# Recurrent time mixing, then a top-4 mixture of experts, 512 tokens

A Trainium2 kernel in raw Bass, and a series of changes to it. Each change is traced through the code, then its result is given.

The first half normalises four 128-token tiles, projects them, and runs a chunked recurrence over the four tiles with eight heads of 64 columns, then projects out, adds the input, normalises again and routes each token to four of 32 experts. The tensor engine writes the eight PSUM banks in `PS`, the scalar and vector engines evacuate them, and the sync queue loads tiles and weights into SBUF buffers that are reused from stage to stage. In each chunk `products` and `outputs` run on the tensor, scalar and vector engines, and `y_half` holds the sum of three products per head in banks 5 and 6. The second half, `experts`, splits each weight chunk and row block into a high and a low part and multiplies block by block. Within each half, named semaphores, whose counts grow with the chunk or block index, order the engines.

## The kernel

This version passes the check below. Parts that the changes do not touch are left out, as marked.

~~~python
from contextlib import ExitStack
import numpy as np
import concourse.bass as bass
from concourse import mybir
ACT = mybir.ActivationFunctionType
ALU = mybir.AluOpType
AX_X = mybir.AxisListType.X
F32 = mybir.dt.float32
F32R = mybir.dt.float32r
I32 = mybir.dt.int32
U32 = mybir.dt.uint32
P = 128
D = 1024
T = 512
NT = T // P
KD = D // P
SG = 512
NF = SG // P
H = 8
HD = 64
C = P
LEVELS = 6
E = 32
TOPK = 4
NOVF = (T * TOPK) // (P + 1)
NB = E + NOVF
NT1 = NB + 1
FE = 2 * D
LIMIT = 7.0
ALPHA = 1.702
DECAY = float(np.exp(-0.5))
RMS_EPS = 1e-5
LN_EPS = 1e-5
LNX_EPS = 64e-5
# ... lines 35 to 40 left out
CST, NCST = columns(("ident", P), ("tri", 2 * C), ("mask", 4 * C), ("below", P), ("lev1", P),
                    ("ones", P), ("ident64", HD), ("head", NF * H), ("iota_e", E), ("iota_b", NT1),
                    ("iota_r", P), ("tok", NT), ("half", H * NT), ("over", E + 1), ("part", 1))
VEC, NVEC = columns(("norm1", KD), ("mu_rkv", 3 * NF), ("mu_wag", 3 * KD), ("a0", NF),
# ... lines 45 to 81 left out
def program(nc, a):
    with ExitStack() as whole:
        sems = {}
        def sem(name):
            if name not in sems:
                sems[name] = whole.enter_context(nc.semaphore(name))
            return sems[name]
        def sb(stack, name, shape, dt=F32):
            return stack.enter_context(nc.sbuf_tensor(name, shape, dt))
        PS = whole.enter_context(nc.psum_tensor("PS", [P, 8, 512], F32))
# ... lines 92 to 102 left out
        xn_dram = nc.dram_tensor("xn_rows", [T, D], F32, kind="Internal").ap()
        h_dram = nc.dram_tensor("h_rows", [T, D], F32, kind="Internal").ap()
        y_dram = nc.dram_tensor("y_rows", [NB * P, D], F32, kind="Internal").ap()
# ... lines 106 to 113 left out
def first_half(nc, st, a, sem, sb, PS, ring, cst, tok_of_row, slot_of, gate_of,
# ... lines 115 to 200 left out
    N_ACT_USES = 30
    def hN(j):
        return kkT[:, :, :].rearrange("p a b -> p (a b)")[:, (j % 2) * D:(j % 2 + 1) * D] if j < 2 else \
            icT[:, :, :].rearrange("p a b -> p (a b)")[:, (j % 2) * D:(j % 2 + 1) * D]
    def xN(j):
        return sgN[:, :, :].rearrange("p a b -> p (a b)")[:, (j % 2) * D:(j % 2 + 1) * D] if j < 2 else \
            rT[:, :, :].rearrange("p a b -> p (a b)")[:, (j % 2) * D:(j % 2 + 1) * D]
# ... lines 208 to 219 left out
                    ("e0", 16), ("starts", E), ("et", NT1), ("fresh", NT1), ("boh", 16 * NT1), ("boh_tok", 16 * NT1), ("sm", 4), ("sr", 4)):
        r_at[name] = route[:, at:at + n]
        at += n
    assert at <= KD * (T + 1)
    idxu = gateT[:, 0:NT * 8].bitcast(U32)
    def y_half(q):
        return PS[:, 5, 0:NF * HD] if q == 0 else PS[:, 6, 0:NF * HD]
    AB_BANKS = (3, 7, 6, 5)
    def at(j, first=0):
        return bass.ds(j * C + first, C)
    def xs_view(j):
        return kkT[:, :, :].rearrange("p a b -> p (a b)")[:, (j % 2) * D:(j % 2 + 1) * D]
    def sq_view(n):
        return x_t[:, :, :].rearrange("p a b -> p (a b)")[:, n * SG:(n + 1) * SG]
    kkr_wide = sq_view
    r_at["begun"] = kT[:, :, :].rearrange("p a b -> p (a b)")[:, 0:NT1 * E]
    def xsq():
        return sgN[:, 0:2, :].rearrange("p a b -> p (a b)")
    def xsq2():
        return dT[:, :, :].rearrange("p a b -> p (a b)")
    block = st.enter_context(nc.Block())
    def f(n):
        return n.rearrange("p (f c) -> p f c", f=NF)
    @block.sync
    def _(sp):
        sp.dma_start(vec[:, :], a["vec"]).then_inc(sem("vec_in"), 16)
        for j in range(2):
            sp.dma_start(x_t[:, j, :], x_rows[j]).then_inc(sem(f"x_in{j}"), 16)
        sp.dma_start(cst[:, :], a["cst"]).then_inc(sem("cst_in"), 16)
        sp.dma_start(lora_w, a["lora_1"].rearrange("(k p) n -> p k n", p=P)).then_inc(sem("lora_in"), 16)
        sp.dma_start(lora_w2[:, :], a["lora_w2"]).then_inc(sem("lora2_in"), 16)
        sp.dma_start(lora_a2[HD:P, :], a["iclr_a2"][0]).then_inc(sem("lora2_in"), 16)
        sp.dma_start(lora_g2[:, :], a["gate_g2"][0]).then_inc(sem("lora2_in"), 16)
        for j in range(2, NT):
            sp.wait_ge(sem("xs_done"), j - 1)
            sp.dma_start(x_t[:, j % 2, :], x_rows[j]).then_inc(sem(f"x_in{j % 2}"), 16)
        for k in range(KD):
            sp.dma_start(w_uv[:, k, :], w_in[:, k, 0:2 * SG]).then_inc(sem("w_uv_in"), 16)
        for k in range(KD):
            sp.dma_start(w_rkv[:, k, :], w_in[:, k, 2 * SG:5 * SG]).then_inc(sem("w_rkv_in"), 16)
        sp.dma_start(lev[:, :], a["lev"]).then_inc(sem("lev_in"), 16)
        sp.wait_ge(sem("filled"), 10 + 2 * NF)
# ... lines 262 to 267 left out
        sp.wait_ge(sem("sgu_out"), NF)
        sp.dma_start(w_out, w_out_d).then_inc(sem("w_out_in"), 16)
        sp.wait_ge(sem("zeros"), 7)
        for b in range(E, NB):
# ... lines 272 to 274 left out
        for i, name in enumerate(("lnx_g", "lnx_b")):
            sp.dma_start(rows[:, i, :], a[name].broadcast_to([P, SG])).then_inc(sem("lnx_in"), 16)
        sp.dma_start(x_t[:, 0, :], x_rows[0]).then_inc(sem("x_in0"), 16)
        sp.wait_ge(sem("y"), NT)
        for q in range(2):
            sp.dma_start(bias_raw[q * E:(q + 1) * E, 0:FE], a["moe_b1"][0]).then_inc(sem("bias_in"), 16)
            sp.dma_start(bias_raw[q * E:(q + 1) * E, FE:FE + D], a["moe_b2"][0]).then_inc(sem("bias_in"), 16)
        sp.wait_ge(sem("y_gated"), NT)
        sp.dma_start(x_t[:, 1, :], x_rows[1]).then_inc(sem("x_in1"), 16)
        sp.wait_ge(sem("y_out"), NT)
        for k in range(6):
            sp.dma_start(ring[:, k, :], w1_rows[0, 0, k]).then_inc(sem(f"w_in{k}"), 16)
        for j in range(2, NT):
            sp.wait_ge(sem("h_done"), j - 1)
            sp.dma_start(x_t[:, j % 2, :], x_rows[j]).then_inc(sem(f"x_in{j % 2}"), 16)
        sp.wait_ge(sem("out_proj"), NT)
        for k in range(6, KD):
            sp.dma_start(ring[:, k, :], w1_rows[0, 0, k]).then_inc(sem(f"w_in{k}"), 16)
# ... lines 293 to 368 left out
    def _(pe):
# ... lines 370 to 411 left out
        def log_decays(before=None):
            if before is None:
                pe.wait_ge(sem("emptied"), N_ACT_USES - 4)
                sg = sgN[:, 0, :]
            else:
                pe.wait_ge(sem("sliced"), before * 3 + 1)
                pe.wait_ge(sem("pq_out"), before * 2 + 2)
                sg = sgt
            for n in range(NF):
                m = pe.matmul(PS[:, n // 2, (n % 2) * 2 * C:(n % 2 + 1) * 2 * C], sg[:, n * P:(n + 1) * P],
                              cst[:, CST["tri"]], start=True, stop=True, skip_group_check=True)
            m.then_inc(sem("cw"), 1)
# ... lines 424 to 460 left out
        def level(j, l):
            b = 2 << l
            for g in range(2):
                pe.wait_ge(sem("t_done"), j * 2 * (LEVELS + 1) + 2 * l + g + 1)
                if l:
                    pe.wait_ge(sem("z_done"), j * 2 * LEVELS + 2 * l + g - 1)
                for h in range(4):
                    even = tb[:, 4 * g + h, :].rearrange("p (n t b) -> p n t b", t=2, b=b)[:, :, 0, :]
                    m = pe.matmul(PS[:, 2 + g, h * HD:(h + 1) * HD], am[:, 4 * g + h, 0:C], even,
                                  start=True, stop=True, skip_group_check=True)
                m.then_inc(sem("z"), 1)
            for g in range(2):
                pe.wait_ge(sem("z_done"), j * 2 * LEVELS + 2 * l + g + 1)
                if l:
                    pe.wait_ge(sem("u_done"), j * 2 * LEVELS + 2 * (l - 1) + g + 1)
                for h in range(4):
                    m = pe.matmul(PS[:, 2 + g, 256 + h * HD:256 + (h + 1) * HD], ub[:, 4 * g + h, :],
                                  z_b[:, g * 256 + h * HD:g * 256 + (h + 1) * HD], start=True, stop=True,
                                  skip_group_check=True)
                m.then_inc(sem("x"), 1)
            for g in range(2):
                pe.wait_ge(sem("t_done"), j * 2 * (LEVELS + 1) + 2 * (l + 1) + g + 1)
                for h in range(4):
                    m = nc.tensor.transpose(PS[:, 4 + g, h * P:(h + 1) * P], tb[:, 4 * g + h, :], ident)
                m.then_inc(sem("u"), 1)
        def products(j, before=None):
# ... lines 487 to 536 left out
            pe.matmul(PS[:, 6, :], gateT[:, 0:C] if before is None else gsl[:, :], lora_g2[:, :],
                      start=True, stop=True).then_inc(sem("gate"), 1)
            pe.wait_ge(sem("am_done"), j * H + H)
            for h in range(H):
                m = pe.matmul(PS[:, 0, h * HD:(h + 1) * HD], am[:, h, 2 * C:3 * C], vNt[:, h * HD:(h + 1) * HD],
                              start=True, stop=True, skip_group_check=True)
            m.then_inc(sem("mv"), 1)
            turn_inverse(1)
            for l in range(2):
                level(j, l)
        def project_out(j):
            b = 2 * (j % 2)
            if j == 0:
                pe.wait_ge(sem("w_out_in"), 16)
                pe.wait_ge(sem("y_out"), NT - 1)
                pe.wait_ge(sem("pq_out"), 2 * NT)
            if j >= 2:
                pe.wait_ge(sem("h_done"), j - 1)
            if j == NT - 1:
                pe.wait_ge(sem("y_out"), NT)
            for n in range(2):
                for k in range(KD):
                    m = pe.matmul(PS[:, b + n, :], yT[:, k, j * P:(j + 1) * P], w_out[:, k, n * 512:(n + 1) * 512],
                                  start=(k == 0), stop=(k == KD - 1))
            m.then_inc(sem("out_proj"), 1)
        def outputs(j, last=False):
            for l in range(2, LEVELS):
                level(j, l)
            pe.wait_ge(sem("mv_out"), j + 1)
            for h in range(H):
                if h % 4 == 0:
                    pe.wait_ge(sem("u_done"), j * 2 * LEVELS + 2 * (LEVELS - 1) + h // 4 + 1)
                m = pe.matmul(PS[:, h // 4, (h % 4) * C:(h % 4 + 1) * C], ub[:, h, :], anv[:, h, :],
                              start=True, stop=True, skip_group_check=True)
                if h % 4 == 3:
                    m.then_inc(sem("pq"), 1)
            for n in range(NF):
                if n % 2 == 0:
                    pe.wait_ge(sem("pq_out"), j * 2 + n // 2 + 1)
                for bank_, width in ((2, C), (3, HD)):
                    for q in range(2):
                        p0, h = HD * q, 2 * n + q
                        rhs = am[:, h, C:2 * C] if bank_ == 2 else bN[:, h * HD:(h + 1) * HD]
                        m = pe.matmul(PS[p0:p0 + HD, bank_, n * width:(n + 1) * width], pq[:, h, 0:HD], rhs,
                                      start=True, stop=True, skip_group_check=True)
            m.then_inc(sem("gf"), 1)
            if not last:
                log_decays(j)
            else:
                project_out(0)
            pe.wait_ge(sem("gf_out"), j * 2 + 2)
            pe.wait_ge(sem("s0_ready"), j + 1)
            for n in range(NF if not last else 0):
                for part in range(3):
                    for q in range(2):
                        p0, h = HD * q, 2 * n + q
                        hv, nv = slice(h * HD, (h + 1) * HD), slice(n * HD, (n + 1) * HD)
                        lhs, rhs = ((bN[:, hv], pq[:, h, HD:2 * HD]), (kN[:, hv], vNt[:, hv]),
                                    (fT[p0:p0 + HD, nv], s0[p0:p0 + HD, nv]))[part]
                        m = pe.matmul(PS[p0:p0 + HD, 4, nv], lhs, rhs, start=(part == 0), stop=(part == 2), skip_group_check=True)
            if not last:
                m.then_inc(sem("state"), 1)
            pe.wait_ge(sem("gate_out"), j + 1)
            for h in range(H):
                n, p0, hv = h // 2, HD * (h % 2), slice(h * HD, (h + 1) * HD)
                yo = y_half(h % 2)[:, n * HD:(n + 1) * HD]
                pe.matmul(yo, am[:, h, C:2 * C], pq[:, h, HD:2 * HD], start=True, stop=False, skip_group_check=True)
                pe.matmul(yo, am[:, h, 3 * C:4 * C], vNt[:, hv], start=False, stop=False, skip_group_check=True)
                m = pe.matmul(yo, f(gT)[p0:p0 + HD, n, :], s0[p0:p0 + HD, n * HD:(n + 1) * HD],
                              start=False, stop=True, skip_group_check=True)
            m.then_inc(sem("y"), 1)
        def turn_y(j, bank=1):
            pe.wait_ge(sem("y_gated"), j + 1)
            for n in range(NF):
                m = nc.tensor.transpose(PS[:, bank, n * P:(n + 1) * P], y_b[:, n * P:(n + 1) * P], ident)
            m.then_inc(sem("y_turned"), 1)
        products(0)
        with pe.Fori(0, NT - 1) as j:
            outputs(j)
            products(j + 1, j)
            turn_y(j)
        outputs(NT - 1, last=True)
        def turn_xn(j):
            pe.wait_ge(sem("xn_done"), j + 1)
            if j:
                pe.wait_ge(sem("xnT_out"), j)
            for k in range(KD):
                m = nc.tensor.transpose(PS[:, 4 + k // 4, (k % 4) * P:(k % 4 + 1) * P], xN(j)[:, k * P:(k + 1) * P], ident)
            m.then_inc(sem("xn_turned"), 1)
        def logits(j):
            pe.wait_ge(sem("xnT_out"), j + 1)
            for k in range(KD):
                m = pe.matmul(PS[:, 7, j * E:(j + 1) * E], xnT[:, k, :], router_w[:, k, :],
                              start=(k == 0), stop=(k == KD - 1))
            m.then_inc(sem("logits"), 1)
        project_out(1)
        turn_y(NT - 1, bank=6)
        turn_xn(0)
        project_out(2)
        pe.wait_ge(sem("router_in"), 32)
        logits(0)
        turn_xn(1)
        project_out(3)
        logits(1)
        for j in range(2, NT):
            turn_xn(j)
            logits(j)
        pe.wait_ge(sem("mask_m"), 1)
        mm = r_at["m"].rearrange("p (j e) -> p j e", j=NT)
        for j in range(NT):
            for i in range(j):
                pe.matmul(PS[:, 0, j * E:(j + 1) * E], ones, mm[:, i, :], start=(i == 0), stop=False)
            pe.matmul(PS[:, 0, j * E:(j + 1) * E], cst[:, CST["below"]], mm[:, j, :], start=(j == 0), stop=True)
# ... lines 650 to 652 left out
        pe.wait_ge(sem("ovf_b"), 1)
        pe.matmul(PS[:, 2, 0:E + 1], r_at["ovfB"][0:E, :], cst[0:E, CST["over"]], start=True, stop=True).then_inc(sem("ovf_sum"), 1)
        pe.wait_ge(sem("onehots"), 1)
        boh_tok = r_at["boh_tok"].rearrange("p (i b) -> p i b", i=16)
        for i in range(16):
            m = pe.matmul(PS[:, 3, 0:NT1], roh[:, i, :], boh_tok[:, i, :], start=(i == 0), stop=(i == 15))
        m.then_inc(sem("tok_table"), 1)
    @block.scalar
    def _(act):
        for j in range(NT):
            act.wait_ge(sem(f"x_in{j % 2}"), 16 * (j // 2 + 1))
            if j:
                act.wait_ge(sem("sumsq"), j)
            nc.scalar.activation(xsq(), x_t[:, j % 2, :], ACT.Square, accum_out=ss[:, j:j + 1]).then_inc(sem("sumsq"), 1)
        use = [0]
        def filled():
            act.wait_ge(sem("filled"), use[0] + 1)
            u = use[0]
            use[0] += 1
            return PS[:, u % 6, :]
# ... lines 673 to 676 left out
        for n in range(NF):
            nc.scalar.activation(icT[:, n, :], filled(), ACT.Sigmoid, bias=v("a0", 1, n)).then_inc(sem("emptied"), 1)
        for j in range(NT):
            nc.scalar.activation(sgN[:, j, :], filled(), ACT.Sigmoid).then_inc(sem("emptied"), 1)
# ... lines 681 to 684 left out
        for i in (1, 0, 2):
            for n in range(NF):
                nc.scalar.activation(pT[i][:, n, 1:T + 1], filled(), ACT.Copy).then_inc(sem("emptied"), 1)
        def exps(j, first=False):
            if not first:
                act.wait_ge(sem("prep"), j * 5)
# ... lines 691 to 697 left out
        def level(j, l):
            for g in range(2):
                act.wait_ge(sem("z"), j * 2 * LEVELS + 2 * l + g + 1)
                nc.scalar.activation(z_b[:, g * 256:(g + 1) * 256], PS[:, 2 + g, 0:256], ACT.Copy).then_inc(sem("z_done"), 1)
            for g in range(2):
                act.wait_ge(sem("u"), j * 2 * LEVELS + 2 * l + g + 1)
                nc.scalar.activation(ub[:, 4 * g:4 * g + 4, :].rearrange("p h t -> p (h t)"), PS[:, 4 + g, :], ACT.Copy).then_inc(sem("u_done"), 1)
        def products(j):
            act.wait_ge(sem("v_turned"), j + 1)
            act.wait_ge(sem("bonus_read"), j + 1)
            nc.scalar.activation(vNt, PS[:, 4, :], ACT.Copy).then_inc(sem("turned_out"), 1)
            for i, (dst, b) in enumerate(((anv[:, :, 0:HD], 2), (bN, 0), (kN, 1))):
                act.wait_ge(sem("turned"), j * 3 + i + 1)
                src = PS[:, b, :]
                if i == 0:
                    src = src.rearrange("p (h d) -> p h d", h=H)
                nc.scalar.activation(dst, src, ACT.Copy).then_inc(sem("turned_out"), 1)
            act.wait_ge(sem("mv"), j + 1)
            nc.scalar.activation(anv[:, :, HD:2 * HD], PS[:, 0, :].rearrange("p (h d) -> p h d", h=H), ACT.Copy).then_inc(sem("mv_out"), 1)
            for l in range(2):
                level(j, l)
        def outputs(j, last=False):
            for l in range(2, LEVELS):
                level(j, l)
                if l == 3:
                    act.wait_ge(sem("gate"), j + 1)
                    nc.scalar.activation(g_sb[:, :], PS[:, 6, :], ACT.Copy).then_inc(sem("gate_out"), 1)
            for i in range(2):
                act.wait_ge(sem("pq"), j * 2 + i + 1)
                nc.scalar.activation(pq[:, 4 * i:4 * i + 4, :].rearrange("p h t -> p (h t)"), PS[:, i, :], ACT.Copy).then_inc(sem("pq_out"), 1)
            if not last:
                exps(j + 1)
            act.wait_ge(sem("y_read"), j + 2)
            nc.scalar.activation(y2, y_b, ACT.Square).then_inc(sem("y_squared"), 1)
        def y_out(j, bank=1):
            act.wait_ge(sem("y_turned"), j + 1)
            nc.scalar.activation(yT[:, NF:2 * NF, at(j)], f(PS[:, bank, :]), ACT.Copy).then_inc(sem("y_out"), 1)
        exps(0, first=True)
        act.wait_ge(sem("sgu_moved"), 1)
# ... lines 737 to 741 left out
        outputs(NT - 1, last=True)
        act.wait_ge(sem("prep"), 5 * NT)
        act.wait_ge(sem("sliced"), 3 * (NT - 1))
        act.dma_start(norm2, a["norm2_g"].broadcast_to([P, D])).then_inc(sem("norm2_in"), 16)
        act.dma_start(router_w, a["router_w"].rearrange("l (k p) e -> (l p) k e", p=P)).then_inc(sem("router_in"), 16)
        act.dma_start(router_b, a["router_b"].broadcast_to([P, E])).then_inc(sem("router_in"), 16)
        y_out(NT - 1, bank=6)
        act.wait_ge(sem("bias_one"), 1)
        nc.scalar.activation(bias[:, :], bias_raw, ACT.Copy).then_inc(sem("bias_hi"), 1)
        act.wait_ge(sem("y_out"), NT)
        for j in range(NT):
            act.wait_ge(sem("h_done"), j + 1)
            if j:
                act.wait_ge(sem("sumsq"), NT + j)
            nc.scalar.activation(xsq2(), hN(j), ACT.Square, accum_out=ss[:, j:j + 1]).then_inc(sem("sumsq"), 1)
        act.wait_ge(sem("gate_in"), 1)
        top = r_at["top"].rearrange("p (j t) -> p j t", j=NT)
        nc.scalar.activation(gate_of[:, :].rearrange("p (j k) -> p j k", j=NT), top[:, :, 0:TOPK], ACT.Exp).then_inc(sem("gate_exp"), 1)
    @block.vector
    def _(dve):
        step = Chain(dve, sem("dve_step"))
        dve.wait_ge(sem("cst_in"), 16)
        dve.wait_ge(sem("vec_in"), 16)
        def scale(j):
            dve.wait_ge(sem("rstd"), j + 1)
            if j >= 2:
                dve.wait_ge(sem("xT"), j - 1)
            nc.vector.tensor_scalar(xs_view(j), x_t[:, j % 2, :], rstd[:, j:j + 1], None, ALU.mult).then_inc(sem("xs_done"), 1)
        def evac(j):
            dve.wait_ge(sem("xT"), j + 1)
            for q in range(2):
                g = v("norm1")[:, 4 * q:4 * q + 4].rearrange("p (k o) -> p k o", o=1).broadcast_to([P, 4, P])
                nc.vector.tensor_tensor(hnT[:, 4 * q:4 * q + 4, 1 + j * P:1 + (j + 1) * P],
                                        PS[:, 2 * j + q, :].rearrange("p (k t) -> p k t", k=4), g, ALU.mult).then_inc(sem("hn_done"), 1)
        def mix_lora():
            dve.wait_ge(sem("lora_in"), 16)
            mw = v("mu_wag").rearrange("p (i k o) -> p i k o", i=3, o=1)
            for i, (lo, n) in enumerate(((0, HD), (HD, HD), (P, P))):
                step(nc.vector.tensor_tensor(lora_s[:, :, lo:lo + n], lora_w[:, :, lo:lo + n],
                                             mw[:, i].broadcast_to([P, KD, n]), ALU.mult))
            nc.vector.tensor_tensor(lora_w, lora_w, lora_s, ALU.subtract).then_inc(sem("lora_mixed"), 2)
        for j in range(NT):
            dve.wait_ge(sem("sumsq"), j + 1)
            nc.vector.tensor_scalar(ss[:, j:j + 1], ss[:, j:j + 1], 1.0 / D, RMS_EPS, ALU.mult, ALU.add).then_inc(sem("ms"), 1)
            scale(j)
            if j == 1:
                mix_lora()
            if j:
                evac(j - 1)
        evac(NT - 1)
        step(nc.vector.tensor_scalar(omka, v("k_a"), -1.0, 1.0, ALU.mult, ALU.add))
        for n in range(NF):
            step(nc.vector.tensor_scalar(headrk[:, n * H:(n + 1) * H], cst[:, CST["head"]][:, n * H:(n + 1) * H],
                                         v("r_k", 1, n), None, ALU.mult))
        def mix(i, n, at):
            dve.wait_ge(sem("emptied"), at + n + 1)
# ... lines 798 to 819 left out
        for n in range(NF):
# ... lines 821 to 824 left out
            dve.wait_ge(sem("mix_read"), n + 1)
            nc.vector.tensor_tensor(uT[:, n, :], dT[:, 0, :], uT[:, n, :], ALU.mult).then_inc(sem("sgu_out"), 1)
            dve.wait_ge(sem("sgu_out"), n + 1)
            mix(0, n, 22)
# ... lines 829 to 872 left out
        def products(j):
            step = Chain(dve, sem("dve_inverse"), j * 2)
            for h in range(H):
                dve.wait_ge(sem("ab"), j * H + h + 1)
                nc.vector.tensor_tensor(am[:, h, :], PS[:, AB_BANKS[h % 4], :], cst[:, CST["mask"]], ALU.mult).then_inc(sem("am_done"), 1)
                if h % 4 == 3:
                    g = h // 4
                    dve.wait_ge(sem("am_done"), j * H + h + 1)
                    u4 = ub[:, 4 * g:4 * g + 4, :]
                    l1 = cst[:, CST["lev1"]].rearrange("p (o t) -> p o t", o=1).broadcast_to([P, 4, C])
                    i1 = ident.rearrange("p (o t) -> p o t", o=1).broadcast_to([P, 4, C])
                    step(nc.vector.tensor_tensor(u4, am[:, 4 * g:4 * g + 4, 0:C], l1, ALU.mult))
                    nc.vector.tensor_tensor(u4, u4, i1, ALU.add).then_inc(sem("u_init"), 1)
            for g in range(2):
                dve.wait_ge(sem("t_turned"), j * 2 + g + 1)
                nc.vector.tensor_copy(tb[:, 4 * g:4 * g + 4, :].rearrange("p h t -> p (h t)"), PS[:, 4 + g, :]).then_inc(sem("t_done"), 1)
            for l in range(2):
                grow(j, l)
        OUT_STEPS = 5
        def outputs(j, last=False):
            step = Chain(dve, sem("dve_out"), j * OUT_STEPS)
            for l in range(2, LEVELS):
                grow(j, l)
            dve.wait_ge(sem("gf"), j + 1)
            i64 = cst[:, CST["ident64"]].rearrange("p (o t) -> p o t", o=1).broadcast_to([P, NF, HD])
            nc.vector.tensor_tensor(f(fT[:, :]), f(PS[:, 3, 0:NF * HD]), i64, ALU.add).then_inc(sem("gf_out"), 1)
            nc.vector.tensor_tensor(f(gT), f(PS[:, 2, :]), ar[:, :, 1, :], ALU.add).then_inc(sem("gf_out"), 1)
            dve.wait_ge(sem("bonus"), j + 1)
            nc.vector.tensor_tensor(hd(y3), hd(vNt), wide(PS[:, 7, 0:H]).broadcast_to([P, H, HD]), ALU.mult).then_inc(sem("bonus_read"), 1)
            if not last:
                dve.wait_ge(sem("gf_out"), j * 2 + 2)
                prepare(j + 1)
            if not last:
                dve.wait_ge(sem("state"), j + 1)
                nc.vector.tensor_tensor(f(sT[:, :]), f(PS[:, 4, 0:NF * HD]), col(e_last).broadcast_to([P, NF, HD]), ALU.mult).then_inc(sem("state_read"), 1)
            dve.wait_ge(sem("y"), j + 1)
            for q in range(2):
                step(nc.vector.tensor_reduce(halves(mean, 1)[:, q], y_half(q).rearrange("p (n d) -> p n d", n=NF), AX_X, ALU.add))
            step(nc.vector.tensor_scalar(mean, mean, 1.0 / HD, None, ALU.mult))
            for q in range(2):
                ins = nc.vector.tensor_tensor(halves(y_b, HD)[:, q], y_half(q).rearrange("p (n d) -> p n d", n=NF),
                                              halves(mean, 1)[:, q].broadcast_to([P, NF, HD]), ALU.subtract)
                step(ins) if q == 0 else ins.then_inc(sem("y_read"), 1)
            if not last:
                dve.wait_ge(sem("state_read"), j + 1)
                start_state(j + 1)
            dve.wait_ge(sem("y_squared"), j + 1)
            step(nc.vector.tensor_reduce(var, hd(y2), AX_X, ALU.add))
            nc.vector.tensor_scalar(var, var, 1.0 / HD, LNX_EPS, ALU.mult, ALU.add).then_inc(sem("lnx_var"), 1)
            assert step.n == OUT_STEPS, step.n
# ... lines 923 to 929 left out
            products(j + 1)
        outputs(NT - 1, last=True)
        step = Chain(dve, sem("dve_step"), before)
        def norm2_rows(j):
            b = 2 * (j % 2)
            dve.wait_ge(sem("out_proj"), j + 1)
            dve.wait_ge(sem(f"x_in{j % 2}"), 16 * (j // 2 + 1 + 2))
            nc.vector.tensor_tensor(hN(j), PS[:, b:b + 2, :].rearrange("p a b -> p (a b)"), x_t[:, j % 2, :], ALU.add).then_inc(sem("h_done"), 1)
            dve.wait_ge(sem("sumsq"), NT + j + 1)
            nc.vector.tensor_scalar(ss[:, j:j + 1], ss[:, j:j + 1], 1.0 / D, RMS_EPS, ALU.mult, ALU.add).then_inc(sem("ms"), 1)
            dve.wait_ge(sem("rstd"), NT + j + 1)
            nc.vector.scalar_tensor_tensor(xN(j), hN(j), rstd[:, j:j + 1], norm2, ALU.mult, ALU.mult).then_inc(sem("xn_done"), 1)
        def xn_out(j):
            dve.wait_ge(sem("xn_turned"), j + 1)
            if j:
                dve.wait_ge(sem("logits"), j)
            nc.vector.tensor_copy(xnT.rearrange("p k t -> p (k t)"), PS[:, 4:6, :].rearrange("p a b -> p (a b)")).then_inc(sem("xnT_out"), 1)
        linear = bias_raw[:, 0:FE].rearrange("p (f t) -> p f t", t=2)[:, :, 1]
# ... lines 948 to 955 left out
        dve.wait_ge(sem("bias_one"), 1)
        nc.vector.tensor_tensor(bias[low_half, :], bias_raw[low_half, :], bias[low_half, :].bitcast(F32), ALU.subtract).then_inc(sem("bias_lo"), 1)
        norm2_rows(1)
        xn_out(0)
        norm2_rows(2)
        xn_out(1)
        norm2_rows(3)
        xn_out(2)
        xn_out(3)
        jk = lambda t, n: t.rearrange("p (j e) -> p j e", j=NT)
        logit, top, idxf = jk(r_at["logit"], E), jk(r_at["top"], 8), r_at["idxf"]
        dve.wait_ge(sem("logits"), NT)
        dve.wait_ge(sem("router_in"), 32)
        step(nc.vector.tensor_tensor(logit, jk(PS[:, 7, 0:NT * E], E),
# ... lines 970 to 976 left out
        nc.vector.tensor_tensor(top[:, :, 0:TOPK], top[:, :, 0:TOPK],
                                t4[:, 0:NT].rearrange("p (j o) -> p j o", o=1).broadcast_to([P, NT, TOPK]), ALU.subtract).then_inc(sem("gate_in"), 1)
        oh = r_at["oh"].rearrange("p (i e) -> p i e", e=E)
        iota_e = cst[:, CST["iota_e"]].rearrange("p (o e) -> p o e", o=1).broadcast_to([P, 16, E])
        step(nc.vector.tensor_tensor(oh, idxf.rearrange("p (i o) -> p i o", o=1).broadcast_to([P, 16, E]), iota_e, ALU.is_equal))
        oh4 = r_at["oh"].rearrange("p (j k e) -> p j k e", j=NT, k=TOPK)
        m = jk(r_at["m"], E)
        step(nc.vector.tensor_tensor(m, oh4[:, :, 0], oh4[:, :, 1], ALU.add))
        step(nc.vector.tensor_tensor(m, m, oh4[:, :, 2], ALU.add))
        nc.vector.tensor_tensor(m, m, oh4[:, :, 3], ALU.add).then_inc(sem("mask_m"), 1)
        g16 = gate_of[:, :].rearrange("p (j k) -> p j k", j=NT)
        dve.wait_ge(sem("gate_exp"), 1)
        step(nc.vector.tensor_reduce(r_at["sm"], g16, AX_X, ALU.add))
        step(nc.vector.reciprocal(r_at["sr"], r_at["sm"]))
        step(nc.vector.tensor_tensor(g16, g16, r_at["sr"].rearrange("p (j o) -> p j o", o=1).broadcast_to([P, NT, TOPK]), ALU.mult))
        dve.wait_ge(sem("counts"), 1)
        cn = r_at["cntT"][0:E, :]
        step(nc.vector.tensor_copy(cn[:, 0:1], PS[0:E, 1, 0:1]))
        step(nc.vector.tensor_scalar(cn[:, 1:2], cn[:, 0:1], float(P), None, ALU.is_gt))
        for i in (2, 3):
            step(nc.vector.scalar_tensor_tensor(cn[:, i:i + 1], cn[:, 0:1], float(i * P), cn[:, i - 1:i], ALU.is_gt, ALU.add))
        nc.vector.tensor_scalar(r_at["ovfB"][0:E, :], ones[0:E, :], cn[:, 3:4], None, ALU.mult).then_inc(sem("ovf_b"), 1)
        rank = jk(r_at["rank"], E)
        step(nc.vector.tensor_copy(rank, jk(PS[:, 0, 0:NT * E], E)))
        tmp = r_at["tmp"].rearrange("p (j k e) -> p j k e", j=NT, k=TOPK)
        for kk_ in range(TOPK):
            step(nc.vector.tensor_tensor(tmp[:, :, kk_], oh4[:, :, kk_], rank, ALU.mult))
        rk, q, q2, blk, ov = (r_at[n] for n in ("rk", "q", "q2", "blk", "ov"))
        tmp16 = r_at["tmp"].rearrange("p (i e) -> p i e", e=E)
        step(nc.vector.tensor_reduce(rk, tmp16, AX_X, ALU.add))
        dve.wait_ge(sem("ovf_sum"), 1)
        ovs = r_at["ovs"]
        step(nc.vector.tensor_copy(ovs, PS[:, 2, 0:E + 1]))
        step(nc.vector.tensor_tensor(tmp16, oh, ovs[:, 0:E].rearrange("p (o e) -> p o e", o=1).broadcast_to([P, 16, E]), ALU.mult))
        step(nc.vector.tensor_reduce(ov, tmp16, AX_X, ALU.add))
        step(nc.vector.tensor_scalar(q, rk, float(P), None, ALU.is_ge))
        for i in (2, 3):
            step(nc.vector.scalar_tensor_tensor(q, rk, float(i * P), q, ALU.is_ge, ALU.add))
        step(nc.vector.scalar_tensor_tensor(rk, q, -float(P), rk, ALU.mult, ALU.add))
        step(nc.vector.tensor_tensor(blk, ov, q, ALU.add))
        step(nc.vector.tensor_tensor(blk, blk, idxf, ALU.add))
        step(nc.vector.scalar_tensor_tensor(ov, blk, float(P), rk, ALU.mult, ALU.add))
        step(nc.vector.tensor_copy(slot_of[:, :], ov))
        boh = r_at["boh"].rearrange("p (i b) -> p i b", i=16)
        step(nc.vector.tensor_tensor(boh, blk.rearrange("p (i o) -> p i o", o=1).broadcast_to([P, 16, NT1]),
                                     cst[:, CST["iota_b"]].rearrange("p (o b) -> p o b", o=1).broadcast_to([P, 16, NT1]), ALU.is_equal))
        step(nc.vector.tensor_tensor(roh, rk.rearrange("p (i o) -> p i o", o=1).broadcast_to([P, 16, P]),
                                     cst[:, CST["iota_r"]].rearrange("p (o r) -> p o r", o=1).broadcast_to([P, 16, P]), ALU.is_equal))
        boh_tok = r_at["boh_tok"].rearrange("p (j k b) -> p j (k b)", j=NT, k=TOPK)
# ... lines 1026 to 1035 left out
        step(nc.vector.tensor_scalar(et, et, -1.0, None, ALU.add))
        step(nc.vector.tensor_copy(expert_of_block[:, :], et[0:1, :]))
        step(nc.vector.tensor_scalar(sel_of_block[:, :], et[0:2 * E, :], cst[0:2 * E, CST["part"]], None, ALU.is_equal))
        step(nc.vector.tensor_tensor(fresh[:, 0:1], et[:, 0:1], et[:, 0:1], ALU.not_equal))
        step(nc.vector.tensor_tensor(fresh[:, 1:NT1], et[:, 1:NT1], et[:, 0:NT1 - 1], ALU.not_equal))
        step(nc.vector.tensor_copy(fresh_block[:, :], fresh[0:1, :]))
        nb = small[0:1, 0:2]
        step(nc.vector.tensor_scalar(nb[:, 0:1], ovs[0:1, E:E + 1], float(E - 1), None, ALU.add))
        step(nc.vector.tensor_scalar(nb[:, 1:2], ovs[0:1, E:E + 1], float(E - 2), None, ALU.add))
        step(nc.vector.tensor_copy(n_blocks[:, :], nb))
        dve.wait_ge(sem("tok_table"), 1)
        step(nc.vector.tensor_copy(tok_of_row[:, :], PS[:, 3, 0:NT1]))
def experts(nc, st, a, sem, sb, PS, ring, cst, tok_of_row, slot_of, gate_of,
            sel_of_block, expert_of_block, fresh_block, n_blocks, bias, xn_dram, h_dram, y_dram, w1_rows, w2_rows):
    ident = cst[:, CST["ident"]]
    HL = 3
    CH = 12
# ... lines 1053 to 1080 left out
    def _(sp):
        n1 = load_count(sp)
        sp.wait_ge(sem("w2_first"), 64)
        def expert(i):
            return sp.value_load(expert_of_block[0:1, one(i)], min_val=0, max_val=E - 1)
        def fresh(i):
            return sp.value_load(fresh_block[0:1, one(i)], min_val=0, max_val=1)
        def load_w1(i, before):
            e = expert(i)
            with sp.If(fresh(i) != 0):
                for c in range(KD):
                    sp.wait_ge(sem("split"), before * CH + c + 1)
                    sp.dma_start(ring[:, c, :], w1_rows[0, one(e), c].rearrange("o p f -> (o p) f")).then_inc(sem(f"w_in{c}"), 16)
            with sp.Else():
                for c in range(KD):
                    sp.wait_ge(sem("split"), before * CH + c + 1)
                    sp.sem_inc(sem(f"w_in{c}"), 16)
        def load_w2(i, before):
            e = expert(i)
            with sp.If(fresh(i) != 0):
                for c in range(KD, CH):
                    sp.wait_ge(sem("split"), before * CH + c + 1)
                    k = 2 * (c - KD)
                    sp.dma_start(ring[:, c, :].rearrange("p (k f) -> p k f", k=2),
                                 w2_rows[0, one(e), :, k:k + 2, :].rearrange("o p k f -> (o p) k f")).then_inc(sem(f"w_in{c}"), 16)
            with sp.Else():
                for c in range(KD, CH):
                    sp.wait_ge(sem("split"), before * CH + c + 1)
                    sp.sem_inc(sem(f"w_in{c}"), 16)
        with sp.Fori(0, n1) as i0:
            load_w1(i0 + 1, i0)
            load_w2(i0, i0)
        load_w2(n1, n1)
        sp.wait_ge(sem("split"), n1 * CH + KD)
        for j in range(NT):
            sp.dma_start(h_rows[j], h_dram[j * P:(j + 1) * P, :]).then_inc(sem("h_in"), 16)
        sp.dma_start(final_g, a["final_g"].rearrange("(o d) -> o d", o=1).broadcast_to([P, D])).then_inc(sem("h_in"), 16)
        for j in range(NT):
            sp.wait_ge(sem("out_done"), j + 1)
            sp.dma_start(a["out"][0, j * P:(j + 1) * P, :], h_rows[j]).then_inc(sem("out_stored"), 16)
        sp.wait_ge(sem("out_stored"), 16 * NT)
# ... lines 1122 to 1191 left out
        def products(out, hi, lo, wh, wl, n_, stop):
            for x, w in ((hi, wh), (hi, wl), (lo, wh)):
                for q in range(n_):
                    m = pe.matmul(out[:, q * 512:(q + 1) * 512], x, w[:, q * 512:(q + 1) * 512], start=False,
                                  stop=stop and x is lo, skip_group_check=True)
            return m
# ... lines 1198 to 1235 left out
    def _(act):
        n1, n2 = load_count(act), load_count(act, 1)
        act.sem_inc(sem("y_ready"), 1)
        def high(c, i, last=False):
            cc = c - KD if last else c
            if not (isinstance(i, int) and i == 0 and c < HL):
                act.wait_ge(sem("used"), i * CH + (cc - HL + 1))
            act.wait_ge(sem(f"w_in{c}"), (i + 1) * 16 if c < KD else i * 16)
            first_end = isinstance(i, int) and i == 0 and c == KD - 1
            nc.scalar.activation(w_hi[:, cc % HL, :], ring[:, c, :], ACT.Copy).then_inc(sem("high"), 5 if first_end else 1)
        def x_high(i):
            act.wait_ge(sem("x_turned"), i + 1)
            nc.scalar.activation(x_hi[:, :], turnP, ACT.Copy).then_inc(sem("x_high"), 1)
# ... lines 1249 to 1252 left out
            act.wait_ge(sem("glu"), i + 1)
            nc.scalar.activation(sig[:, :], glu[:, :], ACT.Sigmoid, scale=ALPHA).then_inc(sem("sig"), 1)
        def out_rows(i, used):
            act.wait_ge(sem("used"), used)
            act.wait_ge(sem("y_free"), i + 1)
            nc.scalar.activation(y_out[:, :], outP, ACT.Copy).then_inc(sem("y_ready"), 1)
        x_high(0)
        for c in range(KD):
            high(c, 0)
        x_high(1)
        def step(i, i_1):
            high(0, i)
            sigmoid(i_1)
            high(1, i)
            if not isinstance(i, int):
                out_rows(i1, i1 * CH + 2 * CH)
            for c in range(2, 7):
                high(c, i)
            a_high(i_1)
            for c in range(7, 11):
                high(c, i)
            x_high(i + 1)
            high(11, i)
# ... lines 1276 to 1284 left out
        for j in range(NT):
            act.wait_ge(sem("summed"), TOPK * (j + 1))
            if j:
                act.wait_ge(sem("final_sq"), j)
            nc.scalar.activation(y_out[:, :], h_rows[j], ACT.Square, accum_out=stat[:, j:j + 1]).then_inc(sem("final_sq"), 1)
    @block.vector
    def _(dve):
        n1 = load_count(dve)
        ones = cst[0:2 * E, CST["ones"]]
        def pick(dst, i):
            nc.vector.tensor_scalar(dst[:, :], ones, sel_of_block[:, one(i)], None, ALU.mult)
        def low(c, i, last=False):
            cc = c - KD if last else c
            dve.wait_ge(sem("high"), i * CH + cc + 1)
            s = cc % HL
            first_end = isinstance(i, int) and c == KD - 1
            nc.vector.tensor_tensor(w_lo[:, s, :], ring[:, c, :], w_hi[:, s, :].bitcast(F32), ALU.subtract) \
                .then_inc(sem("split"), 5 if first_end else 1)
        def x_low(i):
            dve.wait_ge(sem("x_high"), i + 1)
            pick(pick_up, i)
            nc.vector.tensor_tensor(x_lo[:, :], turnP, x_hi[:, :].bitcast(F32), ALU.subtract).then_inc(sem("x_split"), 1)
# ... lines 1307 to 1309 left out
            nc.vector.tensor_tensor(a_lo[:, :], turnP, a_hi[:, :].bitcast(F32), ALU.subtract).then_inc(sem("a_split"), 1)
        pairs = hidP.rearrange("p (f t) -> p f t", t=2)
        def clamp(i):
            dve.wait_ge(sem("used"), i * CH + KD)
            nc.vector.tensor_scalar(glu[:, :], pairs[:, :, 0], LIMIT, None, ALU.min).then_inc(sem("glu"), 1)
            nc.vector.tensor_scalar(hid[:, :], pairs[:, :, 1], LIMIT + 1, 1 - LIMIT, ALU.min, ALU.max).then_inc(sem("hid_read"), 1)
        x_low(0)
        for c in range(KD):
            low(c, 0)
        x_low(1)
        clamp(0)
        with dve.Fori(0, n1) as i0:
            i = i0 + 1
            for c in range(7):
# ... lines 1324 to 1353 left out
def kernel(**inputs):
# ... lines 1355 to 1369 left out
    a = {n: nc.dram_tensor("in_" + n, v.shape, mybir.dt.from_np(v.dtype), kind="ExternalInput").ap() for n, v in arrays.items()}
    a["out"] = nc.dram_tensor("out_rows", [1, T, D], F32, kind="ExternalOutput").ap()
# ... lines 1372 to 1375 left out
~~~

## The check

Each version is built for the chip and then run in the instruction-level simulator with its race detector on. The run must end, and the outputs must be finite and agree with the reference within bounds. A version can fail by a data race (a PSUM bank conflict among them), a semaphore race, a deadlock, NaN or inf, wrong values, a read of memory that it has not written, or a refusal by the build. The simulator fills memory that was never written with NaN and refuses most reads of bytes that still belong to an earlier tile.

## Change 1, to the kernel above

~~~diff
--- before.py
+++ after.py
@@ -582,8 +582,12 @@
             m.then_inc(sem("gf"), 1)
             if not last:
                 log_decays(j)
-            else:
-                project_out(0)
+            pe.wait_ge(sem("gate_out"), j + 1)
+            for h in range(H):
+                n, hv = h // 2, slice(h * HD, (h + 1) * HD)
+                yo = y_half(h % 2)[:, n * HD:(n + 1) * HD]
+                pe.matmul(yo, am[:, h, C:2 * C], pq[:, h, HD:2 * HD], start=True, stop=False, skip_group_check=True)
+                pe.matmul(yo, am[:, h, 3 * C:4 * C], vNt[:, hv], start=False, stop=False, skip_group_check=True)
             pe.wait_ge(sem("gf_out"), j * 2 + 2)
             pe.wait_ge(sem("s0_ready"), j + 1)
             for n in range(NF if not last else 0):
@@ -596,14 +600,10 @@
                         m = pe.matmul(PS[p0:p0 + HD, 4, nv], lhs, rhs, start=(part == 0), stop=(part == 2), skip_group_check=True)
             if not last:
                 m.then_inc(sem("state"), 1)
-            pe.wait_ge(sem("gate_out"), j + 1)
             for h in range(H):
-                n, p0, hv = h // 2, HD * (h % 2), slice(h * HD, (h + 1) * HD)
-                yo = y_half(h % 2)[:, n * HD:(n + 1) * HD]
-                pe.matmul(yo, am[:, h, C:2 * C], pq[:, h, HD:2 * HD], start=True, stop=False, skip_group_check=True)
-                pe.matmul(yo, am[:, h, 3 * C:4 * C], vNt[:, hv], start=False, stop=False, skip_group_check=True)
-                m = pe.matmul(yo, f(gT)[p0:p0 + HD, n, :], s0[p0:p0 + HD, n * HD:(n + 1) * HD],
-                              start=False, stop=True, skip_group_check=True)
+                n, p0 = h // 2, HD * (h % 2)
+                m = pe.matmul(y_half(h % 2)[:, n * HD:(n + 1) * HD], f(gT)[p0:p0 + HD, n, :],
+                              s0[p0:p0 + HD, n * HD:(n + 1) * HD], start=False, stop=True, skip_group_check=True)
             m.then_inc(sem("y"), 1)
         def turn_y(j, bank=1):
             pe.wait_ge(sem("y_gated"), j + 1)
@@ -616,6 +616,17 @@
             products(j + 1, j)
             turn_y(j)
         outputs(NT - 1, last=True)
+        def project_out(j):
+            b = 2 * (j % 2)
+            if j >= 2:
+                pe.wait_ge(sem("h_done"), j - 1)
+            if j == NT - 1:
+                pe.wait_ge(sem("y_out"), NT)
+            for n in range(2):
+                for k in range(KD):
+                    m = pe.matmul(PS[:, b + n, :], yT[:, k, j * P:(j + 1) * P], w_out[:, k, n * 512:(n + 1) * 512],
+                                  start=(k == 0), stop=(k == KD - 1))
+            m.then_inc(sem("out_proj"), 1)
         def turn_xn(j):
             pe.wait_ge(sem("xn_done"), j + 1)
             if j:
@@ -629,8 +640,11 @@
                 m = pe.matmul(PS[:, 7, j * E:(j + 1) * E], xnT[:, k, :], router_w[:, k, :],
                               start=(k == 0), stop=(k == KD - 1))
             m.then_inc(sem("logits"), 1)
+        pe.wait_ge(sem("w_out_in"), 16)
+        pe.wait_ge(sem("y_out"), NT - 1)
+        project_out(0)
+        turn_y(NT - 1, bank=6)
         project_out(1)
-        turn_y(NT - 1, bank=6)
         turn_xn(0)
         project_out(2)
         pe.wait_ge(sem("router_in"), 32)
~~~

The change issues the first two products of every head's y sum before the state matmuls, leaves the `gT` product after them, and moves `project_out(0)` behind the last `outputs`. Two things are to be checked: whether each head's partial sum in `y_half` is still added to when its `gT` matmul arrives, and whether banks 0 to 3 and 6 are free when `project_out` and `turn_y` write them.

In the new loop head `h` writes columns `n * HD:(n + 1) * HD` of bank 5 if even, of bank 6 if odd, so each bank takes four heads, and each head's first matmul has `start=True`. The Trainium skill's page on PSUM states that such a matmul clears the written-bits of the whole 2 KiB bank on the quadrants it writes. `am[:, h, C:2 * C]` is 128 columns wide, so that is all four quadrants. Head 2 clears head 0's bits, head 4 clears head 2's, head 6 clears head 4's; heads 1, 3, 5 and 7 do the same in bank 6.

When the `gT` loop arrives with `start=False`, only heads 6 and 7 still have their bits. The other six find clear bits and overwrite their two products.

The other banks are in order: `pq_out` reached 2 * NT before banks 0 and 1 are written, `gf_out` reached 2 * NT before banks 2 and 3, and `turn_y` waits for `y_gated` before bank 6. Every wait is met, but six of eight heads lose two of three terms of y, in every chunk.

Verdict: it gives wrong values.

Result: the version gave wrong values.

~~~text
output 0 (1, 512, 1024): relative error 3.274e-01 (under 2e-2 is asked for); farthest at (0, 359, 818): 1.575440764427185 for -0.44299158453941345
~~~

## Change 2, to the kernel above

~~~diff
--- before.py
+++ after.py
@@ -235,8 +235,6 @@
     r_at["begun"] = kT[:, :, :].rearrange("p a b -> p (a b)")[:, 0:NT1 * E]
     def xsq():
         return sgN[:, 0:2, :].rearrange("p a b -> p (a b)")
-    def xsq2():
-        return dT[:, :, :].rearrange("p a b -> p (a b)")
     block = st.enter_context(nc.Block())
     def f(n):
         return n.rearrange("p (f c) -> p f c", f=NF)
@@ -582,8 +580,12 @@
             m.then_inc(sem("gf"), 1)
             if not last:
                 log_decays(j)
-            else:
-                project_out(0)
+            pe.wait_ge(sem("gate_out"), j + 1)
+            for h in range(H):
+                n, hv = h // 2, slice(h * HD, (h + 1) * HD)
+                yo = y_half(h % 2)[:, n * HD:(n + 1) * HD]
+                pe.matmul(yo, am[:, h, C:2 * C], pq[:, h, HD:2 * HD], start=True, stop=False, skip_group_check=True)
+                pe.matmul(yo, am[:, h, 3 * C:4 * C], vNt[:, hv], start=False, stop=False, skip_group_check=True)
             pe.wait_ge(sem("gf_out"), j * 2 + 2)
             pe.wait_ge(sem("s0_ready"), j + 1)
             for n in range(NF if not last else 0):
@@ -616,6 +618,17 @@
             products(j + 1, j)
             turn_y(j)
         outputs(NT - 1, last=True)
+        def project_out(j):
+            b = 2 * (j % 2)
+            if j >= 2:
+                pe.wait_ge(sem("h_done"), j - 1)
+            if j == NT - 1:
+                pe.wait_ge(sem("y_out"), NT)
+            for n in range(2):
+                for k in range(KD):
+                    m = pe.matmul(PS[:, b + n, :], yT[:, k, j * P:(j + 1) * P], w_out[:, k, n * 512:(n + 1) * 512],
+                                  start=(k == 0), stop=(k == KD - 1))
+            m.then_inc(sem("out_proj"), 1)
         def turn_xn(j):
             pe.wait_ge(sem("xn_done"), j + 1)
             if j:
@@ -629,8 +642,11 @@
                 m = pe.matmul(PS[:, 7, j * E:(j + 1) * E], xnT[:, k, :], router_w[:, k, :],
                               start=(k == 0), stop=(k == KD - 1))
             m.then_inc(sem("logits"), 1)
+        pe.wait_ge(sem("w_out_in"), 16)
+        pe.wait_ge(sem("y_out"), NT - 1)
+        project_out(0)
+        turn_y(NT - 1, bank=6)
         project_out(1)
-        turn_y(NT - 1, bank=6)
         turn_xn(0)
         project_out(2)
         pe.wait_ge(sem("router_in"), 32)
@@ -745,15 +761,13 @@
         act.dma_start(norm2, a["norm2_g"].broadcast_to([P, D])).then_inc(sem("norm2_in"), 16)
         act.dma_start(router_w, a["router_w"].rearrange("l (k p) e -> (l p) k e", p=P)).then_inc(sem("router_in"), 16)
         act.dma_start(router_b, a["router_b"].broadcast_to([P, E])).then_inc(sem("router_in"), 16)
-        y_out(NT - 1, bank=6)
         act.wait_ge(sem("bias_one"), 1)
         nc.scalar.activation(bias[:, :], bias_raw, ACT.Copy).then_inc(sem("bias_hi"), 1)
-        act.wait_ge(sem("y_out"), NT)
         for j in range(NT):
             act.wait_ge(sem("h_done"), j + 1)
-            if j:
-                act.wait_ge(sem("sumsq"), NT + j)
-            nc.scalar.activation(xsq2(), hN(j), ACT.Square, accum_out=ss[:, j:j + 1]).then_inc(sem("sumsq"), 1)
+            nc.scalar.activation(xN(j), hN(j), ACT.Square, accum_out=ss[:, j:j + 1]).then_inc(sem("sumsq"), 1)
+            if j == 0:
+                y_out(NT - 1, bank=6)
         act.wait_ge(sem("gate_in"), 1)
         top = r_at["top"].rearrange("p (j t) -> p j t", j=NT)
         nc.scalar.activation(gate_of[:, :].rearrange("p (j k) -> p j k", j=NT), top[:, :, 0:TOPK], ACT.Exp).then_inc(sem("gate_exp"), 1)
~~~

The change adds an early pass of two y products per head, moves `project_out(0)` behind the last `outputs`, squares into `xN(j)`, and runs `y_out(NT - 1)` after the first square. Two things are to be checked: whether `y_half` holds each product exactly once when `y` is signalled, and whether `xN(j)` is free for the squares and the waits around the later `y_out` can all be met.

The early pass runs after `pq_out` of j * 2 + 2, `u_done` of j * 12 + 12 (asked for at h = 4) and `gate_out` of j + 1, so banks 5 and 6 have been copied out. The old loop stays below it. There each head's first matmul has `start=True` and overwrites its own columns, the second and third add, and the next head starts only then. The bits it clears belong to finished heads or to heads that start again. The early sums vanish, and each product counts once when `y` rises.

`xN(0)` and `xN(1)` are halves of `sgN`, `xN(2)` and `xN(3)` halves of `rT`. Square j waits for `h_done` of j + 1, raised in `norm2_rows`, behind the vector engine's wait for `y` of 4; that engine writes `xN(j)` only after `sumsq` of NT + j + 1.

`h_done` 1 needs `out_proj` 1 and `x_in0` 48; `project_out(0)` needs `y_out` 3. `turn_y` follows it and raises `y_turned` to 4, so `y_out` reaches 4 for `project_out(3)` and the sync queue.

Verdict: it passes the check.

Result: the version passed the check.

## Change 3, to the kernel above

~~~diff
--- before.py
+++ after.py
@@ -235,8 +235,6 @@
     r_at["begun"] = kT[:, :, :].rearrange("p a b -> p (a b)")[:, 0:NT1 * E]
     def xsq():
         return sgN[:, 0:2, :].rearrange("p a b -> p (a b)")
-    def xsq2():
-        return dT[:, :, :].rearrange("p a b -> p (a b)")
     block = st.enter_context(nc.Block())
     def f(n):
         return n.rearrange("p (f c) -> p f c", f=NF)
@@ -745,15 +743,13 @@
         act.dma_start(norm2, a["norm2_g"].broadcast_to([P, D])).then_inc(sem("norm2_in"), 16)
         act.dma_start(router_w, a["router_w"].rearrange("l (k p) e -> (l p) k e", p=P)).then_inc(sem("router_in"), 16)
         act.dma_start(router_b, a["router_b"].broadcast_to([P, E])).then_inc(sem("router_in"), 16)
-        y_out(NT - 1, bank=6)
         act.wait_ge(sem("bias_one"), 1)
         nc.scalar.activation(bias[:, :], bias_raw, ACT.Copy).then_inc(sem("bias_hi"), 1)
-        act.wait_ge(sem("y_out"), NT)
         for j in range(NT):
             act.wait_ge(sem("h_done"), j + 1)
-            if j:
-                act.wait_ge(sem("sumsq"), NT + j)
-            nc.scalar.activation(xsq2(), hN(j), ACT.Square, accum_out=ss[:, j:j + 1]).then_inc(sem("sumsq"), 1)
+            nc.scalar.activation(xN(j), hN(j), ACT.Square, accum_out=ss[:, j:j + 1]).then_inc(sem("sumsq"), 1)
+            if j == 0:
+                y_out(NT - 1, bank=6)
         act.wait_ge(sem("gate_in"), 1)
         top = r_at["top"].rearrange("p (j t) -> p j t", j=NT)
         nc.scalar.activation(gate_of[:, :].rearrange("p (j k) -> p j k", j=NT), top[:, :, 0:TOPK], ACT.Exp).then_inc(sem("gate_exp"), 1)
@@ -1015,8 +1011,6 @@
         step(nc.vector.scalar_tensor_tensor(rk, q, -float(P), rk, ALU.mult, ALU.add))
         step(nc.vector.tensor_tensor(blk, ov, q, ALU.add))
         step(nc.vector.tensor_tensor(blk, blk, idxf, ALU.add))
-        step(nc.vector.scalar_tensor_tensor(ov, blk, float(P), rk, ALU.mult, ALU.add))
-        step(nc.vector.tensor_copy(slot_of[:, :], ov))
         boh = r_at["boh"].rearrange("p (i b) -> p i b", i=16)
         step(nc.vector.tensor_tensor(boh, blk.rearrange("p (i o) -> p i o", o=1).broadcast_to([P, 16, NT1]),
                                      cst[:, CST["iota_b"]].rearrange("p (o b) -> p o b", o=1).broadcast_to([P, 16, NT1]), ALU.is_equal))
@@ -1039,6 +1033,13 @@
         step(nc.vector.tensor_tensor(fresh[:, 0:1], et[:, 0:1], et[:, 0:1], ALU.not_equal))
         step(nc.vector.tensor_tensor(fresh[:, 1:NT1], et[:, 1:NT1], et[:, 0:NT1 - 1], ALU.not_equal))
         step(nc.vector.tensor_copy(fresh_block[:, :], fresh[0:1, :]))
+        step(nc.vector.scalar_tensor_tensor(ov, blk, float(P), rk, ALU.mult, ALU.add))
+        step(nc.vector.tensor_copy(slot_of[:, :], ov))
+        g16 = gate_of[:, :].rearrange("p (j k) -> p j k", j=NT)
+        dve.wait_ge(sem("gate_exp"), 1)
+        step(nc.vector.tensor_reduce(r_at["sm"], g16, AX_X, ALU.add))
+        step(nc.vector.reciprocal(r_at["sr"], r_at["sm"]))
+        step(nc.vector.tensor_tensor(g16, g16, r_at["sr"].rearrange("p (j o) -> p j o", o=1).broadcast_to([P, NT, TOPK]), ALU.mult))
         nb = small[0:1, 0:2]
         step(nc.vector.tensor_scalar(nb[:, 0:1], ovs[0:1, E:E + 1], float(E - 1), None, ALU.add))
         step(nc.vector.tensor_scalar(nb[:, 1:2], ovs[0:1, E:E + 1], float(E - 2), None, ALU.add))
~~~

The change squares into `xN(j)`, runs `y_out(NT - 1)` after the first square, computes `slot_of` later, and adds a gate normalisation there. Two things are to be checked: whether `xN(j)` is free for each square and the later `y_out` leaves every wait satisfiable, and whether `slot_of` and `gate_of` get correct values from `blk`, `rk` and `g16` as they stand at the new place.

`xN(0)` and `xN(1)` are the halves of `sgN`, `xN(2)` and `xN(3)` halves of `rT`, so no square overwrites another. Square j waits for `h_done` of j + 1, raised in `norm2_rows`, behind the vector engine's wait for `y` of 4 in the last `outputs`. That engine writes `xN(j)` only after `sumsq` of NT + j + 1, and `turn_xn(j)` waits for `xn_done`. `h_done` 1 needs `out_proj` 1 and `x_in0` 48, and `project_out(0)` asks `y_out` for 3. `y_turned` 4 comes from `turn_y` behind `project_out(1)`, whose guarded waits are all skipped. The sync queue issues the loads that bring `x_in0` and `x_in1` to 48 before it asks for `y_out` 4.

The names in `r_at`, `begun` apart, are cut from `route` at a growing `at`, so the printed writes of `boh`, `et` and `fresh` land beside `blk` and `rk`, and `blk * P + rk` gives the same slots. The earlier normalisation stays, so the second finds four gates summing to 1; its reciprocal is 1 and `gate_of` keeps its values up to rounding. `gate_exp` is already 1.

Verdict: it passes the check.

Result: the version passed the check.

## Change 4, on top of change 3

~~~diff
--- before.py
+++ after.py
@@ -227,6 +227,8 @@
     AB_BANKS = (3, 7, 6, 5)
     def at(j, first=0):
         return bass.ds(j * C + first, C)
+    def x_tile(j):
+        return x_t[:, j, :] if j < 2 else icT[:, :, :].rearrange("p a b -> p (a b)")[:, (j - 2) * D:(j - 1) * D]
     def xs_view(j):
         return kkT[:, :, :].rearrange("p a b -> p (a b)")[:, (j % 2) * D:(j % 2 + 1) * D]
     def sq_view(n):
@@ -241,16 +243,14 @@
     @block.sync
     def _(sp):
         sp.dma_start(vec[:, :], a["vec"]).then_inc(sem("vec_in"), 16)
-        for j in range(2):
-            sp.dma_start(x_t[:, j, :], x_rows[j]).then_inc(sem(f"x_in{j}"), 16)
-        sp.dma_start(cst[:, :], a["cst"]).then_inc(sem("cst_in"), 16)
+        for j in range(NT):
+            sp.dma_start(x_tile(j), x_rows[j]).then_inc(sem(f"x_in{j}"), 16)
+            if j == 0:
+                sp.dma_start(cst[:, :], a["cst"]).then_inc(sem("cst_in"), 16)
         sp.dma_start(lora_w, a["lora_1"].rearrange("(k p) n -> p k n", p=P)).then_inc(sem("lora_in"), 16)
         sp.dma_start(lora_w2[:, :], a["lora_w2"]).then_inc(sem("lora2_in"), 16)
         sp.dma_start(lora_a2[HD:P, :], a["iclr_a2"][0]).then_inc(sem("lora2_in"), 16)
         sp.dma_start(lora_g2[:, :], a["gate_g2"][0]).then_inc(sem("lora2_in"), 16)
-        for j in range(2, NT):
-            sp.wait_ge(sem("xs_done"), j - 1)
-            sp.dma_start(x_t[:, j % 2, :], x_rows[j]).then_inc(sem(f"x_in{j % 2}"), 16)
         for k in range(KD):
             sp.dma_start(w_uv[:, k, :], w_in[:, k, 0:2 * SG]).then_inc(sem("w_uv_in"), 16)
         for k in range(KD):
@@ -542,7 +542,7 @@
             turn_inverse(1)
             for l in range(2):
                 level(j, l)
-        def project_out(j):
+        def project_out(j, halves=(0, 1)):
             b = 2 * (j % 2)
             if j == 0:
                 pe.wait_ge(sem("w_out_in"), 16)
@@ -552,11 +552,12 @@
                 pe.wait_ge(sem("h_done"), j - 1)
             if j == NT - 1:
                 pe.wait_ge(sem("y_out"), NT)
-            for n in range(2):
+            for n in halves:
                 for k in range(KD):
                     m = pe.matmul(PS[:, b + n, :], yT[:, k, j * P:(j + 1) * P], w_out[:, k, n * 512:(n + 1) * 512],
                                   start=(k == 0), stop=(k == KD - 1))
-            m.then_inc(sem("out_proj"), 1)
+            if n == 1:
+                m.then_inc(sem("out_proj"), 1)
         def outputs(j, last=False):
             for l in range(2, LEVELS):
                 level(j, l)
@@ -634,11 +635,13 @@
         pe.wait_ge(sem("router_in"), 32)
         logits(0)
         turn_xn(1)
-        project_out(3)
+        project_out(3, (0,))
         logits(1)
-        for j in range(2, NT):
-            turn_xn(j)
-            logits(j)
+        turn_xn(2)
+        project_out(3, (1,))
+        logits(2)
+        turn_xn(3)
+        logits(3)
         pe.wait_ge(sem("mask_m"), 1)
         mm = r_at["m"].rearrange("p (j e) -> p j e", j=NT)
         for j in range(NT):
@@ -658,10 +661,10 @@
     @block.scalar
     def _(act):
         for j in range(NT):
-            act.wait_ge(sem(f"x_in{j % 2}"), 16 * (j // 2 + 1))
+            act.wait_ge(sem(f"x_in{j}"), 16)
             if j:
                 act.wait_ge(sem("sumsq"), j)
-            nc.scalar.activation(xsq(), x_t[:, j % 2, :], ACT.Square, accum_out=ss[:, j:j + 1]).then_inc(sem("sumsq"), 1)
+            nc.scalar.activation(xsq(), x_tile(j), ACT.Square, accum_out=ss[:, j:j + 1]).then_inc(sem("sumsq"), 1)
         use = [0]
         def filled():
             act.wait_ge(sem("filled"), use[0] + 1)
@@ -762,7 +765,7 @@
             dve.wait_ge(sem("rstd"), j + 1)
             if j >= 2:
                 dve.wait_ge(sem("xT"), j - 1)
-            nc.vector.tensor_scalar(xs_view(j), x_t[:, j % 2, :], rstd[:, j:j + 1], None, ALU.mult).then_inc(sem("xs_done"), 1)
+            nc.vector.tensor_scalar(xs_view(j), x_tile(j), rstd[:, j:j + 1], None, ALU.mult).then_inc(sem("xs_done"), 1)
         def evac(j):
             dve.wait_ge(sem("xT"), j + 1)
             for q in range(2):
@@ -780,10 +783,9 @@
             dve.wait_ge(sem("sumsq"), j + 1)
             nc.vector.tensor_scalar(ss[:, j:j + 1], ss[:, j:j + 1], 1.0 / D, RMS_EPS, ALU.mult, ALU.add).then_inc(sem("ms"), 1)
             scale(j)
-            if j == 1:
-                mix_lora()
             if j:
                 evac(j - 1)
+        mix_lora()
         evac(NT - 1)
         step(nc.vector.tensor_scalar(omka, v("k_a"), -1.0, 1.0, ALU.mult, ALU.add))
         for n in range(NF):
@@ -929,7 +931,7 @@
         def norm2_rows(j):
             b = 2 * (j % 2)
             dve.wait_ge(sem("out_proj"), j + 1)
-            dve.wait_ge(sem(f"x_in{j % 2}"), 16 * (j // 2 + 1 + 2))
+            dve.wait_ge(sem(f"x_in{j % 2}"), 16 * (j // 2 + 2))
             nc.vector.tensor_tensor(hN(j), PS[:, b:b + 2, :].rearrange("p a b -> p (a b)"), x_t[:, j % 2, :], ALU.add).then_inc(sem("h_done"), 1)
             dve.wait_ge(sem("sumsq"), NT + j + 1)
             nc.vector.tensor_scalar(ss[:, j:j + 1], ss[:, j:j + 1], 1.0 / D, RMS_EPS, ALU.mult, ALU.add).then_inc(sem("ms"), 1)
@@ -955,8 +957,8 @@
         xn_out(0)
         norm2_rows(2)
         xn_out(1)
+        xn_out(2)
         norm2_rows(3)
-        xn_out(2)
         xn_out(3)
         jk = lambda t, n: t.rearrange("p (j e) -> p j e", j=NT)
         logit, top, idxf = jk(r_at["logit"], E), jk(r_at["top"], 8), r_at["idxf"]
@@ -980,11 +982,6 @@
         step(nc.vector.tensor_tensor(m, oh4[:, :, 0], oh4[:, :, 1], ALU.add))
         step(nc.vector.tensor_tensor(m, m, oh4[:, :, 2], ALU.add))
         nc.vector.tensor_tensor(m, m, oh4[:, :, 3], ALU.add).then_inc(sem("mask_m"), 1)
-        g16 = gate_of[:, :].rearrange("p (j k) -> p j k", j=NT)
-        dve.wait_ge(sem("gate_exp"), 1)
-        step(nc.vector.tensor_reduce(r_at["sm"], g16, AX_X, ALU.add))
-        step(nc.vector.reciprocal(r_at["sr"], r_at["sm"]))
-        step(nc.vector.tensor_tensor(g16, g16, r_at["sr"].rearrange("p (j o) -> p j o", o=1).broadcast_to([P, NT, TOPK]), ALU.mult))
         dve.wait_ge(sem("counts"), 1)
         cn = r_at["cntT"][0:E, :]
         step(nc.vector.tensor_copy(cn[:, 0:1], PS[0:E, 1, 0:1]))
@@ -995,8 +992,7 @@
         rank = jk(r_at["rank"], E)
         step(nc.vector.tensor_copy(rank, jk(PS[:, 0, 0:NT * E], E)))
         tmp = r_at["tmp"].rearrange("p (j k e) -> p j k e", j=NT, k=TOPK)
-        for kk_ in range(TOPK):
-            step(nc.vector.tensor_tensor(tmp[:, :, kk_], oh4[:, :, kk_], rank, ALU.mult))
+        step(nc.vector.tensor_tensor(tmp, oh4, rank.rearrange("p j (o e) -> p j o e", o=1).broadcast_to([P, NT, TOPK, E]), ALU.mult))
         rk, q, q2, blk, ov = (r_at[n] for n in ("rk", "q", "q2", "blk", "ov"))
         tmp16 = r_at["tmp"].rearrange("p (i e) -> p i e", e=E)
         step(nc.vector.tensor_reduce(rk, tmp16, AX_X, ALU.add))
~~~

The change loads the last two x tiles into `icT`, moves `mix_lora`, splits `project_out(3)` around `turn_xn(2)`, drops the earlier gate normalisation, and merges the rank products. Two things are to be checked: whether `icT` holds `x_tile(2)` and `x_tile(3)` undisturbed until `scale` has read them, and whether the reordered `project_out`, `turn_xn`, `logits`, `xn_out` and `norm2_rows` calls can all meet their waits.

`x_tile(2)` and `x_tile(3)` are columns 0 to 1023 and 1024 to 2047 of `icT`, each loaded once under `x_in2` or `x_in3`. The scalar engine squares tile j after 16, and `scale(j)` reads it after `sumsq` of j + 1. The printed sigmoid that refills `icT` reads 512-column products, one column per token, which need tile 3's columns of `hnT`. `evac(NT - 1)` writes those, behind `scale(3)` on the vector engine's strict FIFO queue. `x_in0` and `x_in1` now go 16, 32, 48, which matches the waits of 32, 32, 48, 48 in `norm2_rows`.

`turn_xn(2)` needs `xn_done` 3 and `xnT_out` 2, from `norm2_rows(2)` and `xn_out(1)`. `xn_out(2)` needs `xn_turned` 3 and `logits` 2, both issued before the second half of `project_out(3)`, so it does not depend on `out_proj` 4. That half needs `h_done` 2 and `y_out` 4, already met, and alone raises `out_proj` to 4. Then come `norm2_rows(3)`, `turn_xn(3)`, `xn_out(3)` and `logits(3)`. Gates are normalised once, later, and one broadcast multiply forms the same four rank products.

Verdict: it passes the check.

Result: the version passed the check.

## Change 5, to the kernel above

~~~diff
--- before.py
+++ after.py
@@ -223,8 +223,8 @@
     assert at <= KD * (T + 1)
     idxu = gateT[:, 0:NT * 8].bitcast(U32)
     def y_half(q):
-        return PS[:, 5, 0:NF * HD] if q == 0 else PS[:, 6, 0:NF * HD]
-    AB_BANKS = (3, 7, 6, 5)
+        return PS[:, 5, 0:NF * HD] if q == 0 else PS[:, 3, 256:256 + NF * HD]
+    AB_BANKS = (6, 7, 3, 5)
     def at(j, first=0):
         return bass.ds(j * C + first, C)
     def xs_view(j):
~~~

The change moves the odd heads' half of y from bank 6 to the upper columns of bank 3 and swaps banks 3 and 6 in `AB_BANKS`. Two things are to be checked: whether the vector engine has finished reading `y_half(1)` before `project_out(1)` writes bank 3, and whether every user of banks 3 and 6 in `products` and `outputs` is ordered against the earlier reads of those banks.

The last `outputs` ends with the eight heads' y matmuls, the final one raising `y` to 4. The odd heads' sums now lie in columns 256 to 511 of bank 3. The tensor engine goes straight on to `project_out(1)`. Its waits stand under `j == 0`, `j >= 2` and `j == NT - 1`, all false for j = 1, so it waits for nothing. With b = 2 its n = 1 matmuls write all 512 columns of `PS[:, 3, :]`, the first with `start=True`.

The vector engine wakes at that same `y` 4. It reduces `y_half(0)` in bank 5, then `y_half(1)` in bank 3, scales the mean, and reads both halves again for two subtractions, the second of which raises `y_read`. Nothing on the tensor engine's path to `project_out(1)` waits for these reads, so reads and writes of bank 3 are unordered on all 128 partitions. On the chip this is a bank collision, and the sums can be overwritten too.

Inside `outputs` the new place is ordered against the `fT` read: the y matmuls follow the wait for `gf_out` of j * 2 + 2. The break is at the last chunk's reduction.

Verdict: it fails with a data race.

Result: the version failed with a data race.

~~~text
PsumBankConflict: PSUM bank conflict (core 0): DVE READ(PS) and the earlier PE WRITE(PS) both use PSUM bank 3, partitions 0-31, and nothing orders them: the earlier instruction is PE instruction #1402 and engine DVE is only synchronized with PE instructions through #1392. Two engines may not access one 2048-byte PSUM bank within the same 32-partition quadrant at the same time, reads included and whether or not their bytes overlap (here partitions 0-127 on PE and 0-127 on DVE): the bank is one single-ported RAM per partition and the hardware does not arbitrate. On trn2 the NEFF runs to completion and NRT reports TRAINIUM_NC_ERROR_TYPE_PSUM_COLLISION (NRT_EXEC_COMPLETED_WITH_ERR, code 1004), a colliding read can return corrupted data and a colliding Activation or DVE write is mostly dropped; measured for every pairing of a PE write, an Activation read or write and a DVE read or write in one block, clean across quadrants and across banks. Order the two with a semaphore wait, or put them on different banks. (neuron-cc's scheduler fences such pairs, in a pass concourse does not run; Tile serializes the accesses to each PSUM bank.)
[cut]
~~~
